# A change to a kernel

A Trainium2 kernel in raw Bass. Each change is traced through the code before it is run; then its result is given, and at the end why.

## The inputs

From the reference program:

~~~python
D_MODEL = 1024
BATCH = 1
SEQ = 128
DEPTH = 2
DEC_BATCH = 1
DEC_SEQ = 256
PAST_LEN = 128
GRID_W = 64
N_HEADS = 8
N_KV_HEADS = 4
HEAD_DIM = 64
KV_GROUP = N_HEADS // N_KV_HEADS
ROPE_THETA = 10000.0
Q_BLOCK = 128
ATTN_Q_W = N_HEADS * HEAD_DIM
ATTN_KV_W = N_KV_HEADS * HEAD_DIM
GMLP_GROUPS = 4
GMLP_CHUNK = 128
GMLP_GROUP_W = 128
GMLP_W = GMLP_GROUPS * GMLP_GROUP_W
DN_HEADS = 4
DN_DK = 128
DN_DV = 128
DN_W = DN_HEADS * DN_DV
DN_CHUNK = 64
CONV_K = 5
N_DIR = 2
N_BRANCH = 3
BRANCH_W = 512
IN_SIZES = (ATTN_Q_W, ATTN_KV_W, ATTN_KV_W, GMLP_W, GMLP_W, 3 * DN_W, N_DIR * DN_HEADS, N_DIR * DN_HEADS, DN_W, N_BRANCH * D_MODEL)
IN_W = sum(IN_SIZES)
FFN_DIM = 2816
N_EXPERTS = 8
TOP_K = 2
EXPERT_DIM = 1408
N_MOD = 6
EPS = 1e-6
kernel_name = 'hybrid_diffusion_prefix_trunk_step'
~~~

The reference program's inputs, by name, type and shape:

~~~text
x_prompt: float32 [1, 128, 1024]
x_sample: float32 [1, 256, 1024]
cache_attn_k: float32 [1, 2, 128, 4, 64]
cache_attn_v: float32 [1, 2, 128, 4, 64]
state_delta: float32 [1, 2, 2, 4, 128, 128]
c: float32 [1, 1024]
c_ctx: float32 [1024]
ada_w: float32 [2, 1024, 6144]
ada_b: float32 [2, 6144]
norms: float32 [2, 4, 1024]
w_in: float32 [2, 1024, 7184]
qk_norm: float32 [2, 2, 64]
gmlp_norm: float32 [2, 512]
gmlp_ws: float32 [2, 4, 128, 128]
gmlp_bs: float32 [2, 4, 128]
dn_conv: float32 [2, 5, 1536]
dn_a_log: float32 [2, 2, 4]
dn_dt_bias: float32 [2, 2, 4]
dn_norm: float32 [2, 128]
w_branch: float32 [2, 3, 512, 1024]
w_out: float32 [2, 1024, 1024]
ffn_w_gate: float32 [1, 1024, 2816]
ffn_w_up: float32 [1, 1024, 2816]
ffn_w_down: float32 [1, 2816, 1024]
moe_router: float32 [1, 1024, 8]
moe_w_gate: float32 [1, 8, 1024, 1408]
moe_w_up: float32 [1, 8, 1024, 1408]
moe_w_down: float32 [1, 8, 1408, 1024]
~~~

## The kernel

This version passes the check below. Parts that the changes do not touch are left out, as marked.

~~~python
import math
from contextlib import ExitStack
import numpy as np
import concourse.bass as bass
from concourse import mybir
F32 = mybir.dt.float32
F32R = mybir.dt.float32r
BF16 = mybir.dt.bfloat16
U32 = mybir.dt.uint32
I32 = mybir.dt.int32
ALU = mybir.AluOpType
ACT = mybir.ActivationFunctionType
AX = mybir.AxisListType
P = 128
D = 1024
KT = D // P
DEPTH = 2
CTX, LAT = 128, 256
TOK = CTX + LAT
# ... lines 20 to 22 left out
DNH, DK = 4, 128
CHUNK = 64
CONV_K = 5
# ... lines 26 to 41 left out
    at = [expert_at(item, side) for item, side in BY_RANK]
# ... lines 43 to 47 left out
FG, FE = FFN // P, ED // P
# ... lines 49 to 51 left out
CROW = CTX + LAT + 4 * (CONV_K // 2)
COUT = CROW - (CONV_K - 1)
LAT0 = CTX + 4
SEG = ((0, 0, CTX), (1, CTX, TOK))
T_QKV, T_BA, T_A, T_BT, T_UV, T_G, T_Z = 0, 12, 13, 19, 20, 26, 50
# ... lines 57 to 125 left out
def build(nc, cst_d, x_prompt, x_sample, cache_k, cache_v, state_in, c, c_ctx, ada_w, ada_b, norms, w_in, qk_norm,
# ... lines 127 to 129 left out
    with ctx:
# ... lines 131 to 143 left out
        GT = sb_at("gates", 24 * TOK)
        CV = sb_at("conv", 12 * COUT)
        KK_ = sb("ktok", NT * 512)
# ... lines 147 to 161 left out
        dsq = v3(GT[:, 12 * CROW:12 * CROW + 8 * COUT], 8)
        cv = v3(CV[:, :], 12)
# ... lines 164 to 166 left out
        ident, inclL, inclU, same, ones = (cst[:, i * P:(i + 1) * P] for i in range(5))
# ... lines 168 to 177 left out
        HQ = [slice(32 * g, 32 * (g + 1)) for g in range(DNH)]
# ... lines 179 to 232 left out
        hT_hi = v3(upper("hT_hi", "work", 7168, KT * TOK)[:, :], KT)
        hT_lo = v3(upper("hT_lo", "hT", 0, KT * TOK)[:, :], KT)
        granules = upper("w_gran", "work", 3072, SLOT)[:, :].rearrange("p (g k n) -> p g k n", g=4, k=KT)
        ba_hi, ba_lo = (v3(x, KT) for x in (lambda b: (b[:, 0:P], b[:, P:2 * P]))(upper("ba_split", "oT", 4352, 2 * P)))
# ... lines 237 to 270 left out
        before, item = v3(route[:, 2 * P:2 * P + NE * NE], NE), route[:, 2 * P + NE * NE:2 * P + NE * NE + NI]
# ... lines 272 to 320 left out
        baT = KK_[0:16, 1024:1024 + TOK]
# ... lines 322 to 324 left out
        banks = ctx.enter_context(nc.psum_tensor("bank", [P, 8 * 512], F32))
        B = [banks[:, 512 * i:512 * (i + 1)] for i in range(8)]
# ... lines 327 to 329 left out
        S = {n: sem(n) for n in PER}
# ... lines 331 to 369 left out
        def after(v):
# ... lines 371 to 384 left out
        def wait(eng, name, layer, n):
            if PER[name] * layer + n > 0:
                eng.wait_ge(S[name], PER[name] * layer + n)
        def linker(eng, step):
            n = [0]
            def link(ins):
                n[0] += 1
                ins.then_inc(step, 1)
                eng.wait_ge(step, n[0])
# ... lines 394 to 398 left out
        for layer, at in enumerate(ADA_AT):
# ... lines 400 to 406 left out
        M_GU, M_DN, M_SLOT = 6, 4, 5
# ... lines 408 to 416 left out
        def wblock(layer, i, m, split=False):
            s0 = slot(at_ring("w", layer, i)) * SLOT
            return v3((ringS if split else ring)[:, s0:s0 + SLOT], KT)[:, :, P * m:P * (m + 1)]
        def raw_unit(layer, i, split=False):
# ... lines 421 to 434 left out
        def feature_bank(n):
            return B[(n if n < T_G else n + 1) % 2]
# ... lines 437 to 448 left out
        def freed(eng, unit):
# ... lines 450 to 454 left out
            elif kind in ("w", "w_hi"):
                layer, i = at
                if i < 14:
                    wait(eng, "proj_mm", layer, WIN_END[i])
# ... lines 459 to 564 left out
        def m_lower(eng, op, j, h, i, done):
            eng.wait_ge(mw_hi, M_IT * i + parts_to(j) + h + 1)
            op.tensor_tensor(m_half(m_place(j, visit_of(i), True), j, h), m_half(m_place(j, visit_of(i)), j, h), m_half(w_upper[j % 2], j, h).bitcast(F32),
                             ALU.subtract).then_inc(done, 1)
# ... lines 569 to 582 left out
        def _(sp):
            def load(unit, dst, src):
                sp.dma_start(dst, src).then_inc(s_slot[slot(unit)], 16)
# ... lines 586 to 588 left out
            for u, (kind, *at) in enumerate(order):
# ... lines 590 to 601 left out
                if kind == "w" and at[1] == 9:
                    sp.wait_ge(s_zero, at[0] + 1)
                    sp.dma_start((xslots, yslots)[at[0]].rearrange("(i p) n -> p i n", p=P),
                                 RX[:, 6144:7168].unsqueeze(1).to_broadcast([P, NI, D])).then_inc(zero_out, 16)
# ... lines 606 to 673 left out
            for j in range(M_SLOT, M_GU + M_DN):
                place_free(0, j)
                moe_load(None, j, 0)
                if j == M_SLOT + 3:
                    for done in moved:
                        sp.wait_ge(done, 32)
# ... lines 680 to 711 left out
            for t in range(NT):
                sp.wait_ge(xo_ev, t + 1)
                dst = y_prompt[0] if t == 0 else y_sample[0, (t - 1) * P:t * P, :]
                sp.dma_start(dst, yrow[0][:, t]).then_inc(y_out, 16)
            sp.wait_ge(y_out, 16 * NT)
        @block.gpsimd
        def _(pool):
            link = linker(pool, pool_step)
            def bc(ap, n):
                return ap.unsqueeze(2).to_broadcast([ap.shape[0], ap.shape[1], n])
# ... lines 722 to 731 left out
            for layer in range(DEPTH):
# ... lines 733 to 736 left out
                for dst, src in ((v3(baw, KT), w_in[layer, :, C_BA:C_BA + 16].rearrange("(k p) n -> p k n", p=P)),
# ... lines 738 to 742 left out
                    pool.dma_start(dst, src).then_inc(lw_in, 16)
# ... lines 744 to 756 left out
                nc.gpsimd.tensor_tensor(ba_lo, v3(baw, KT), ba_hi.bitcast(F32), ALU.subtract).then_inc(S["p_lo"], 1)
# ... lines 758 to 770 left out
                for pair in range(3):
# ... lines 772 to 782 left out
                    for d in range(2):
                        t = TILE[pair][d]
                        wait(pool, "d_e", layer, 4 * pair + 3 + d)
                        nc.gpsimd.tensor_tensor(D_QEG[d], D_QEG[d], cv[:, 0:4, TCOL[t]:TCOL[t] + P], ALU.mult)
                    for s in range(1, LAST + 1):
                        for d in range(2):
# ... lines 789 to 792 left out
                            nc.gpsimd.tensor_tensor(D_C[d], D_M[d], lm[:, s, d].unsqueeze(1).to_broadcast([P, DNH, CHUNK]),
# ... lines 794 to 816 left out
            for done in moved:
                pool.wait_ge(done, 32)
# ... lines 819 to 835 left out
        def _(pe):
            mm = nc.tensor.matmul
            def tr(out, in_):
                return nc.tensor.transpose(out, in_, ident)
# ... lines 840 to 865 left out
            def keep_warm(b, n, t=0):
                for _ in range(n):
                    mm(B[b][:, t * P:(t + 1) * P], ident, ident, start=True, stop=True)
            def ada_quads(units, b, between=()):
                for i, n in enumerate(units):
                    if i < len(between):
                        keep_warm(7, between[i])
# ... lines 873 to 875 left out
            def turn_x(layer, idx, between=None, ks=range(KT)):
                for k in ks:
                    if k == 4 and between:
                        between()
# ... lines 880 to 888 left out
            def gain_row(layer, a, g, half, b):
                for k in range(4):
                    last = mm(B[b][:, k * P:(k + 1) * P], mod[:, layer, a, 4 * half + k, g:g + 1].to_broadcast([P, P]), ident,
                              start=True, stop=True)
                last.then_inc(S["gr_mm"], 1)
            def bank_free(layer, n):
                wait(pe, "proj_ev", layer, n - 1)
            def feature_step(layer, n, i, m, k):
                out, hi, lo = feature_bank(n)[:, 0:TOK], upper_block(layer, i, m)[:, k], wblock(layer, i, m, True)[:, k]
                mm(out, hi, hT_hi[:, k], start=k == 0, stop=False)
                mm(out, hi, hT_lo[:, k], start=False, stop=False)
# ... lines 900 to 912 stand in the diff
                    keep_warm(1, 6)
                wait(pe, "p_lo" if n else "v_lo", layer, lo_n(n // 4, n % 4) + 1)
                for k in range(KT):
# ... lines 916 to 925 stand in the diff
                        hi = [granules[:, 2 * g:2 * g + 2, k] for k in range(KT)]
                    else:
                        s0 = slot(at_ring("w_hi", layer, i)) * SLOT
                        hi = [v3(ringS[:, s0:s0 + SLOT], KT)[:, k, 256 * g:256 * (g + 1)] for k in range(KT)]
# ... lines 930 to 937 stand in the diff
                            wait(pe, "proj_ev", layer, T_UV)
                        elif g == 0 and n < T_G:
                            wait(pe, "proj_ev", layer, n + t - 2 if n < T_BT else n if t == 2 else n + t - 5)
                        out = B[token_bank(n + t)][:, 256 * g:256 * (g + 1)]
                        ts = slice(t * P, (t + 1) * P)
                        for k in range(KT):
                            mm(out, hT_hi[:, k, ts], hi[k], start=k == 0, stop=False)
                            mm(out, hT_lo[:, k, ts], hi[k], start=False, stop=False)
# ... lines 946 to 951 stand in the diff
                        between()
            for layer in range(DEPTH):
                at = ADA_AT[layer]
                def unit(i):
                    return at_ring("w", layer, i)
                if layer == 0:
                    pe.wait_ge(sc_ok, 1)
                    turn_x(layer, 0, ks=range(4))
# ... lines 960 to 967 left out
                        ada_turn(ADA_AT[0]["n4"], 7, ada_buf)
                        keep_warm(1, 5)
                    turn_x(layer, 0, n4_turn)
                for n in range(12):
                    feature_tile(layer, n)
                    for q, u in enumerate(at["p"]):
                        if n == P_AT[q]:
                            for half in range(2):
# ... lines 976 to 981 stand in the diff
                    wait(pe, "dsq", layer, 1)
                    for i in range(2):
                        for h in range(DNH):
                            last = mm(B[2 + i][HQ[h], 0:COUT], ones[:, 0:32], dsq[:, DNH * i + h], start=True, stop=True)
                    last.then_inc(S["dst"], 1)
                token_tiles(layer, T_A + 3, 4, row_sums)
                wait(pe, "proj_ev", layer, T_A + 1)
                for t in range(NT):
# ... lines 990 to 1002 stand in the diff
                    for t in range(NT):
                        c0 = 32 * t
                        mm(B[7][:, c0:c0 + 4], inclU, gg[:, t, 0:4], start=True, stop=True)
                        mm(B[7][:, c0 + 4:c0 + 8], inclL, gg[:, t, 4:8], start=True, stop=True)
                        mm(B[7][:, c0 + 8:c0 + 16], same, gg[:, t], start=True, stop=True)
                        last = mm(B[7][:, c0 + 16:c0 + 32], ones, gm[:, t].rearrange("p c n -> p (c n)"), start=True, stop=True)
                    last.then_inc(S["gc_mm"], 1)
                token_tiles(layer, T_UV + 3, 6, decay_sums)
                wait(pe, "qkn", layer, 9)
                for i, j0 in ((0, 8), (1, 4)):
                    for t in range(NT):
                        b = 2 + 3 * i + t
                        if b == 4:
                            wait(pe, "proj_ev", layer, T_UV + 6)
                        if b == 7:
                            wait(pe, "gc_v", layer, 1)
                        for h in range(DNH):
                            last = tr(B[b][:, h * P:(h + 1) * P], cv[:, j0 + h, TCOL[t]:TCOL[t] + P])
# ... lines 1021 to 1055 left out
                def at_step(i):
                    t, j = divmod(i, 4)
                    return t, j // 2, j % 2, P if t == 0 else TOK
# ... lines 1059 to 1096 left out
                wait(pe, "proj_ev", layer, T_UV + 6)
# ... lines 1098 to 1107 left out
                def fill(pair, spot):
                    units = dict(FILL)[spot]
                    for i in range(nfill[0], nfill[0] + units):
                        n, k = divmod(i, KT)
                        if k == 0:
                            wait(pe, "v_lo", layer, 13 + n + 1)
                            bank_free(layer, T_G + n)
# ... lines 1115 to 1117 left out
                def lanes(bank, lhsT, rhs):
                    for first in range(2):
                        for h in range(DNH):
# ... lines 1121 to 1124 left out
                def crossed(bank, lhsT, rhs):
                    for h in range(DNH):
# ... lines 1127 to 1130 left out
                eye2 = [eyeP.unsqueeze(1).to_broadcast([P, DNH, CHUNK])] * 2
                keep_warm(2, 2)
                wait(pe, "at_o", layer, 3)
                for pair in range(3):
                    fill(pair, "head")
                    dn_ada = at[("d0", "d1")[pair]] if pair < 2 else ()
                    for n in dn_ada:
                        bank_free(layer, T_G + 8 * pair + 1)
# ... lines 1139 to 1142 left out
                    for d in range(2):
                        t = TILE[pair][d]
                        for h in range(DNH):
                            last = mm(B[2 + 3 * d][:, h * P:(h + 1) * P], gg[:, t, 4 * d + h:4 * d + h + 1].to_broadcast([P, P]),
                                      inclU if d == 0 else inclL, start=True, stop=True)
                        last.then_inc(S["d_x"], 1)
                    for half, j0 in ((0, 4), (1, 0)):
                        for d in range(2):
                            for h in range(DNH):
                                for c in range(2):
                                    c0 = TCOL[TILE[pair][d]] + CHUNK * c
                                    last = mm(lane_bank(3, d, half)[CH[c], h], cv[:, 4 + h, c0:c0 + CHUNK], cv[:, j0 + h, c0:c0 + CHUNK],
# ... lines 1155 to 1184 left out
                    for x in range(2):
                        for h in range(DNH):
# ... lines 1187 to 1190 left out
                    for x in range(2):
                        for h in range(DNH):
# ... lines 1193 to 1197 left out
                    for step in range(2):
                        n = 2 * pair + step
                        rows_of = [CH[step], CH[1 - step]]
                        wait(pe, "d_uwe", layer, 2 * pair + 2)
                        if step:
# ... lines 1203 to 1205 left out
                        for h in range(DNH):
                            for d in range(2):
                                r = rows_of[d]
                                last = mm(B[2 + 3 * d][r, h * P:(h + 1) * P], D_KW[d][:, h, r], state[:, d, h], start=False, stop=h == DNH - 1)
                        last.then_inc(S["s_ws"], 1)
                        wait(pe, "d_kd", layer, 2 * pair + 2)
                        for h in range(DNH):
# ... lines 1213 to 1216 left out
                        fill(pair, f"ws{step}")
                        wait(pe, "s_vn", layer, n + 1)
                        for h in range(DNH):
# ... lines 1220 to 1223 left out
                        for h in range(DNH):
                            for d in range(2):
                                r = rows_of[d]
                                last = mm(B[3 + 3 * d][r, h * P:(h + 1) * P], D_QK[d][r, h], D_VN[d][r, h], start=False, stop=h == DNH - 1)
                        last.then_inc(S["s_o"], 1)
                        if step == 0:
                            fill(pair, "so0")
                assert nfill[0] == 24 * KT
                wait(pe, "proj_ev", layer, T_Z)
                token_tiles(layer, T_Z, 13)
                ada_quads(at["oc"], 6)
                for t in range(NT):
                    wait(pe, "oc_v", layer, t + 2)
                    for h in range(DNH):
# ... lines 1238 to 1241 left out
                for m in range(8):
# ... lines 1243 to 1250 left out
                    for b in range(3):
                        out = B[2 + 3 * (m % 2) + b][:, 0:TOK]
# ... lines 1253 to 1315 left out
                def gate_up(j, it=None):
                    first = 2 * j + (2 * FF_LOOP * it if it is not None else 0)
                    parts = [(v3(hi, KT), v3(lo, KT)) for _, hi, lo in ff_parts(j)]
                    for n in range(4):
                        r, g = divmod(n, 2) if j else (n % 2, n // 2)
                        done, used = ((gu_g, gu_s), (gu_u, gu_h))[g]
# ... lines 1322 to 1326 left out
                        split_product(B[2 * g + r][:, 0:TOK], lambda k: hi[:, k, r * P:(r + 1) * P],
                                      lambda k: lo[:, k, r * P:(r + 1) * P], hT_hi, hT_lo, KT,
                                      h_ready if (j, r, g) == (0, 0, 0) and it is None else None).then_inc(done, 1)
# ... lines 1330 to 1361 left out
                else:
                    for k in range(KT):
                        wait(pe, "h_d" if k % 2 else "h_a", layer, 4 + k // 2 + 1)
                        last = mm(B[6][ADA_M * (k % 4):ADA_M * (k % 4 + 1), 0:TOK], rtw[:, NE * k:NE * k + ADA_M], hT[:, k], start=k < 4, stop=k >= 4)
# ... lines 1366 to 1374 left out
                    for t in range(NT):
                        last = mm(B[6][:, TOK + NE * t:TOK + NE * (t + 1)], lrow[:, t * P:(t + 1) * P], quarter_sum, start=True, stop=True)
# ... lines 1377 to 1431 left out
                    def side_turn(s, b):
                        pe.wait_ge(side_g, gated(s, b))
                        for m in range(2):
                            part = CH[0] if P * m >= side_cols(b, 1) else slice(0, P)
                            n = part.stop
                            last = nc.tensor.transpose(side_bank(s)[:, P * m:P * m + n], side_h[s % 2][part, P * m:P * (m + 1)], ident[part, 0:n])
# ... lines 1438 to 1453 left out
                    def main_slot(j, i):
                        outs = [B[x][:, 0:b_width(j // 2)] for x in GU_BANK[j // 2]] if j < M_GU else [B[x][:, :] for x in OUT_BANK]
                        x_hi, x_lo, n_k, done = (xg_hi, xg_lo, KT, mg_mm) if j < M_GU else (ehid_hi, ehid_lo, FE, dn_mm)
                        for h in parts_of(j):
                            m_split(pe, j, h, i)
                            product(outs, j, h, visit_of(i), x_hi, x_lo, n_k).then_inc(done, 1)
                    def main_visit(i, v=None):
# ... lines 1461 to 1479 left out
                        for j in range(M_GU, M_GU + M_DN):
# ... lines 1481 to 1484 left out
                            if v is not None and j >= M_GU + 2 and pair_next(v):
                                side_slot(after(v), j - M_GU - 2)
                    def pair_visit(i, v):
                        a, c = VISITS[v][1], VISITS[v + 1][1]
                        for j in range(M_GU + M_DN):
# ... lines 1490 to 1518 left out
                            elif j == 8:
                                if pair_next(v):
                                    side_slot(after(v), 0)
                                side_slot(v + 1, 8)
                                side_slot(v + 1, 9)
                            elif pair_next(v):
                                side_slot(after(v), 1)
# ... lines 1526 to 1542 left out
        def _(act):
            go = nc.scalar.activation
            link = linker(act, act_step)
            def copy(out, in_):
                return go(out, in_, ACT.Copy)
# ... lines 1548 to 1558 left out
            def row_copies(layer, idx, qs, bank):
                for q in qs:
                    wait(act, "gr_mm", layer, 4 * idx + q + 1)
                    copy(gain_rows[idx][:, q // 2, 512 * (q % 2):512 * (q % 2 + 1)], B[bank[q]][:, :]).then_inc(S["gr_ev"], 1)
            def h_upper(layer, idx, split=True, between=None):
                act.wait_ge(mod_ok, 4 * layer + 2 * idx + 1)
                for k in range(0, KT, 2):
                    if k == 2 and between:
                        between()
# ... lines 1568 to 1572 left out
                    if split:
                        for i, made in enumerate(("h_a", "h_d")):
                            wait(act, made, layer, 4 * idx + k // 2 + 1)
                            copy(hT_hi[:, k + i], hT[:, k + i]).then_inc(S["h_hi"], 1)
            def upper_w(layer, i, m):
# ... lines 1578 to 1582 left out
                if 4 <= q < 16:
                    wait(act, "proj_mm", layer, q - 3)
                elif 16 <= q < 28 and m < 2:
                    wait(act, "half_mm", layer, i - 3)
                elif 16 <= q < 28:
                    wait(act, "proj_mm", layer, (T_A + 3, T_A + 6, T_UV + 3)[i - 4])
                copy(upper_block(layer, i, m), wblock(layer, i, m)).then_inc(S["w_up"], 1)
            def ff_upper(j, it=None, only=slice(0, 2)):
# ... lines 1591 to 1593 left out
                for raw, hi, _ in ff_parts(j)[only]:
                    copy(hi, raw).then_inc(w_hi, 1)
            def ada_copy(units, b, buf):
                act.wait_ge(ada_mm, units[-1] + 1)
                copy(buf[:, 0:512], B[b][:, :]).then_inc(ada_ev, 1)
            for layer in range(DEPTH):
                at = ADA_AT[layer]
                def evac(n, out, func=ACT.Copy, width=512):
                    wait(act, "proj_mm", layer, n + 1)
                    src = B[token_bank(n)] if T_A <= n < T_G or n >= T_Z else feature_bank(n)
                    go(out, src[:, 0:width], func).then_inc(S["proj_ev"], 1)
# ... lines 1605 to 1609 left out
                if layer == 0:
                    h_upper(layer, 0, between=lambda: upper_w(0, 0, 0))
# ... lines 1612 to 1618 left out
                act.wait_ge(lw_in, 16 * (7 + 6 * layer))
                copy(ba_hi, v3(baw, KT)).then_inc(S["w_up"], 1)
                wait(act, "pads", layer, 1)
                for j in range(12):
                    wait(act, "proj_mm", layer, j + 1)
                    copy(pre[:, j, 2:2 + CTX], feature_bank(j)[:, 0:CTX])
                    copy(pre[:, j, CTX + 6:CTX + 6 + LAT], feature_bank(j)[:, CTX:TOK]).then_inc(S["proj_ev"], 1)
                    upper_w(layer, (j + 4) // 4, j % 4)
# ... lines 1627 to 1633 stand in the diff
                for t in range(NT):
                    wait(act, "proj_mm", layer, T_A + t + 1)
                    for a in range(2):
                        src = B[token_bank(T_A + t)][:, 256 * a:256 * a + 256].rearrange("p (b c d) -> p b c d", b=2, c=2)
                        dst = qkv[:, t, 256 * a:256 * a + 256].rearrange("p (c b d) -> p b c d", b=2, c=2)
                        last = copy(dst, src)
                    last.then_inc(S["proj_ev"], 1)
                    if t == 2:
# ... lines 1642 to 1644 left out
                    go(CV[:, 4 * t * COUT:4 * (t + 1) * COUT], CV[:, 4 * t * COUT:4 * (t + 1) * COUT], ACT.Silu).then_inc(S["silu"], 1)
                wait(act, "silu", layer, 3)
                go(GT[:, 12 * CROW:12 * CROW + 8 * COUT], CV[:, 0:8 * COUT], ACT.Square).then_inc(S["dsq"], 1)
                for m in range(2):
                    upper_w(layer, 5, m)
                wait(act, "dst", layer, 1)
                go(dsq[:, 0], B[2][:, 0:COUT], ACT.Sqrt, bias=eps128, scale=float(DK))
                go(dsq[:, 1], B[3][:, 0:COUT], ACT.Sqrt, bias=eps1).then_inc(S["droot"], 1)
                for t in range(NT):
                    evac(T_A + 3 + t, qkv[:, t, 512:1024])
                wait(act, "proj_mm", layer, T_BT + 1)
                copy(ba, v3(B[0][:, 0:48], NT)).then_inc(S["proj_ev"], 1)
                for m in range(2, 4):
                    upper_w(layer, 5, m)
                wait(act, "proj_ev", layer, T_BT + 1)
# ... lines 1660 to 1671 left out
                for t in range(NT):
                    evac(T_UV + t, uB[:, t], ACT.Gelu_apprx_tanh)
                for m in range(2, 4):
                    upper_w(layer, 6, m)
                for t in range(NT):
                    evac(T_UV + 3 + t, vB[:, t], ACT.Gelu_apprx_tanh)
                wait(act, "proj_ev", layer, T_UV + 6)
                wait(act, "qkn", layer, 9)
# ... lines 1680 to 1687 left out
                for i in range(6):
                    wait(act, "kvt_mm", layer, i + 1)
                    dst = vtok[:, i] if i < 3 else ktok[:, i - 3]
                    copy(dst, v3(B[2 + i][:, :], 4)).then_inc(S["kvt_ev"], 1)
                for i in range(6):
# ... lines 1693 to 1695 left out
                    elif i < 5:
                        copy(kTt[:, :, 256 * (i - 3):256 * (i - 2)], v3(B[2 + i][:, :], 2)).then_inc(S["tr_ev"], 1)
                    else:
                        copy(wsT, B[7][:, :]).then_inc(S["tr_ev"], 1)
                for t in range(NT):
                    wait(act, "b_t", layer, t + 1)
                    copy(oT[:, 1, :, t * P:(t + 1) * P], v3(B[5 + t][:, :], 4)).then_inc(S["b_ev"], 1)
                n_at = 4 * NT
                for i in range(n_at + 4):
                    if i < n_at:
                        t, j = divmod(i, 4)
                        w = P if t == 0 else TOK
# ... lines 1708 to 1717 left out
                    if 1 <= i <= n_at:
                        j = i - 1
                        w = P if j < 4 else TOK
# ... lines 1721 to 1723 left out
                        copy(PTb[:, j % 2, :, 0:w], two(6, w)).then_inc(S["at_pt"], 1)
                    if i >= 7 and i % 4 == 3:
                        t = i // 4 - 1
                        wait(act, "at_ot", layer, t + 1)
                        copy(oT[:, 0, :, t * P:(t + 1) * P], v3(B[t % 2][:, :], 4)).then_inc(S["at_o"], 1)
                ngate, nup = [0], [3]
                def gates_of(pair, spot):
                    while ngate[0] < filled(pair, spot):
                        evac(T_G + ngate[0], gates[:, ngate[0]], width=TOK)
# ... lines 1733 to 1736 left out
                for pair in range(3):
# ... lines 1738 to 1747 left out
                    for s in range(1, LAST + 1):
                        wait(act, "d_w", layer, 5 * pair + s)
                        for x in range(2):
                            copy(D_VT[x], lane_bank(2, x)).then_inc(S["d_we"], 1)
# ... lines 1752 to 1754 left out
                    for half in range(2):
                        copy(D_KWs[:, :, :, CH[half]], kw_bank(half)).then_inc(S["d_uwe"], 1)
# ... lines 1757 to 1765 left out
                for t in range(NT):
                    wait(act, "oc_mm", layer, 3)
                    copy(oT[:, 2, :, t * P:(t + 1) * P], v3(B[2 + t][:, :], 4)).then_inc(S["oc_ev"], 1)
                wait(act, "proj_ev", layer, T_Z)
# ... lines 1770 to 1772 left out
                def split_unit(i):
# ... lines 1774 to 1776 left out
                    copy(wb_hi[(i - 15) % 2], raw_unit(layer, i)).then_inc(S["o_up"], 1)
                def split_out(name):
# ... lines 1779 to 1781 left out
                    copy(wo_upper(name), raw_unit(layer, i)[:, k0:k1]).then_inc(S["o_up"], 1)
                def split_merged(m):
                    wait(act, "br_ev", layer, m + 1)
                    copy(merged_hi[:, m], merged[:, m]).then_inc(S["o_up"], 1)
                sigmoids(0)
                wait(act, "oc_ev", layer, 3)
                for b in range(3):
                    copy(o_hi[:, 4 * b:4 * b + 4], oT[:, b]).then_inc(S["o_up"], 1)
# ... lines 1790 to 1818 left out
                def silu(idx, r, later):
# ... lines 1820 to 1822 left out
                    go(sgb[:, r], B[r][:, 0:TOK], ACT.Silu).then_inc(gu_s, 1)
# ... lines 1824 to 1846 left out
                else:
# ... lines 1848 to 1853 left out
                    for n in range(2 * NT):
                        copy(h2tok[:, n // 2, 512 * (n % 2):512 * (n % 2 + 1)], B[H_BANK[n]][:, :]).then_inc(ht_ev, 1)
# ... lines 1856 to 1859 left out
                    def gathered(i):
                        for half in range(2):
                            act.wait_ge(ga_mm, 2 * i + half + 1)
                            copy(xg_hi[:, 4 * half:4 * half + 4], v3(B[4 + half][:, :], 4)).then_inc(ga_ev, 1)
                    def hidden_upper(b, i):
                        act.wait_ge(th_mm, M_BLK * i + b + 1)
                        n = b_width(b) // P
                        copy(ehid_hi[:, 4 * b:4 * b + n], v3(B[TURN_BANK[b]][:, 0:n * P], n)).then_inc(hh_ok, 1)
# ... lines 1868 to 1875 left out
                    def out_half(half, i):
                        act.wait_ge(dn_mm, D_IT * i + D_IT)
                        copy(ytok[:, 512 * half:512 * (half + 1)], B[OUT_BANK[half]][:, :]).then_inc(yt_ok, 1)
                    def side_rows(s):
                        act.wait_ge(side_t, turned("rows", s))
                        copy(side_x[:, 0:4], v3(B[ROWS_AT[0]][:, :], 4))
                        copy(side_x[:, 4:8], v3(B[ROWS_AT[1]][:, :], 4)).then_inc(side_u, 1)
# ... lines 1883 to 1887 left out
                    def side_copy(s, b):
                        act.wait_ge(side_t, turned(s, b))
                        out, turned_b = side_ht[s % 2][:, 4 * b:], v3(side_bank(s)[:, 0:2 * P], 2)
                        for y in range(2):
                            n = side_cols(b, y) // P
                            last = copy(out[:, 2 * y:2 * y + n], turned_b[:, 0:n, SIDE * y:SIDE * (y + 1)])
                        last.then_inc(side_u, 1)
                    def side_outs(s):
# ... lines 1896 to 1898 left out
                        copy(side_y[s % 2], B[SIDE_DOWN[s % 2]][:, :]).then_inc(side_yt, 1)
# ... lines 1900 to 1985 left out
            for q, b in enumerate((0, 1, 5, 7)):
                wait(act, "gr_mm", DEPTH - 1, 4 + q + 1)
                copy(grow[:, q // 2, 512 * (q % 2):512 * (q % 2 + 1)], B[b][:, :]).then_inc(S["gr_ev"], 1)
# ... lines 1989 to 2002 left out
        def _(dve):
# ... lines 2004 to 2011 left out
            def bc(ap, n):
                return ap.unsqueeze(2).to_broadcast([ap.shape[0], ap.shape[1], n])
# ... lines 2014 to 2018 left out
            def ada_take(units, b):
# ... lines 2020 to 2022 left out
                dst = mod[:, layer].rearrange("p a k s -> p (a k) s")[:, 4 * i0:4 * (i0 + n_u)].rearrange("p (u m) s -> p u m s", u=n_u)
                bias = adab[:, layer, 4 * i0:4 * (i0 + n_u)].rearrange("p (u m) -> p u m", u=n_u).unsqueeze(3).to_broadcast([P, n_u, 4, 2])
                v.tensor_tensor(dst, B[b][:, 0:8 * n_u].rearrange("p (m u s) -> p u m s", m=4, u=n_u), bias, ALU.add).then_inc(ada_cp, 1)
# ... lines 2026 to 2037 left out
            def x_diag(layer, idx, t):
                wait(dve, "x_rt", layer, NT * idx + t + 1)
                link(v.reciprocal(xss[:, t:t + 1], xss[:, t:t + 1]))
                v.tensor_scalar(diag[:, t], ident, xss[:, t:t + 1], None, ALU.mult).then_inc(S["x_dg"], 1)
            def h_lower(layer, idx, split=True, between=None):
                def lower_h(k):
                    wait(dve, "h_hi", layer, KT * idx + k + 1)
                    v.tensor_tensor(hT_lo[:, k], hT[:, k], hT_hi[:, k].bitcast(F32), ALU.subtract).then_inc(S["h_v"], 1)
                dve.wait_ge(mod_ok, 4 * layer + 2 * idx + 1)
                for k in range(1, KT, 2):
# ... lines 2048 to 2056 left out
                    if k == 1 and between:
                        between()
                if split:
                    lower_h(KT - 1)
            for layer in range(DEPTH):
# ... lines 2062 to 2073 left out
                if layer == 0:
                    h_lower(layer, 0, between=lambda: lower_block(0, 0))
# ... lines 2076 to 2081 left out
                for j in range(12):
                    wait(dve, "proj_ev", layer, j + 1)
                    w = cwT[:, layer, :, j]
                    link(v.tensor_scalar(cv[:, j], pre[:, j, 0:COUT], w[:, 0:1], None, ALU.mult))
                    for k in range(1, CONV_K):
                        ins = v.scalar_tensor_tensor(cv[:, j], pre[:, j, k:k + COUT], w[:, k:k + 1], cv[:, j], ALU.mult, ALU.add)
                        if k < CONV_K - 1:
                            link(ins)
                    ins.then_inc(S["conv"], 1)
                    if j - 1 == P_AT[len(at["p"]) - 1]:
                        ada_take(at["p"], 2)
                nlow = [0]
                def lower_gates(count):
                    while nlow[0] < count:
                        lower_block(7 + nlow[0] // 4, nlow[0] % 4)
                        nlow[0] += 1
                for q in range(16, 22):
# ... lines 2099 to 2107 stand in the diff
                dve.wait_ge(lw_in, 16 * (7 + 6 * layer))
# ... lines 2109 to 2114 stand in the diff
                v.tensor_scalar(gm[:, :, 0], gg, chsel[:, 0:1], None, ALU.mult)
                v.tensor_scalar(gm[:, :, 1], gg, chsel[:, 1:2], None, ALU.mult).then_inc(S["g_ok"], 1)
                wait(dve, "a_rt", layer, 1)
                link(v.reciprocal(ass, ass))
                qk = qkv[:, :, 0:768].rearrange("p t (h d) -> p t h d", d=HD)
                link(v.tensor_tensor(qk, qk, v3(ass, NT).unsqueeze(3).to_broadcast([P, NT, 12, HD]), ALU.mult))
                for t in range(NT):
                    q2 = qkv[:, t, 0:768].rearrange("p (h d) -> p h d", d=HD)
                    v.tensor_tensor(q2[:, 0:8], q2[:, 0:8], qkgain[:, 0:64].unsqueeze(1).to_broadcast([P, 8, HD]), ALU.mult)
                    last = v.tensor_tensor(q2[:, 8:12], q2[:, 8:12], qkgain[:, 64:128].unsqueeze(1).to_broadcast([P, 4, HD]), ALU.mult)
# ... lines 2125 to 2130 stand in the diff
                    cos, sin = (rope[:, t - 1, f].unsqueeze(1).to_broadcast([P, 12, 2, HD // 4]) for f in range(2))
                    for o, x, f in ((rt[0], x1, cos), (rt[1], x2, sin), (rt[2], x1, sin), (rt[3], x2, cos)):
                        last = v.tensor_tensor(o, x, f, ALU.mult)
                    link(last)
                    v.tensor_tensor(x1, rt[0], rt[1], ALU.subtract)
                    last = v.tensor_tensor(x2, rt[2], rt[3], ALU.add)
                    if t == 1:
                        link(last)
# ... lines 2139 to 2161 left out
                for i in range(n_at + 3):
                    if i < n_at:
                        w = P if i < 4 else TOK
# ... lines 2165 to 2178 left out
                for pair in range(3):
# ... lines 2180 to 2185 left out
                    for d in range(2):
                        v.tensor_tensor(D_QK[d], D_VT[d], inclB[:, d].unsqueeze(1).to_broadcast([P, DNH, CHUNK]), ALU.min)
# ... lines 2188 to 2199 left out
                    eye, rows_mask = (x.unsqueeze(1).to_broadcast([P, DNH, CHUNK]) for x in (eyeP, lm_rows))
                    wait(dve, "d_mt", layer, pair + 1)
                    for d in range(2):
                        last = v.tensor_tensor(D_U[d], lane_bank(4, d), lm[:, 0, 1 - d].unsqueeze(1).to_broadcast([P, DNH, CHUNK]), ALU.mult)
# ... lines 2204 to 2226 left out
                    for step in range(2):
                        n = 2 * pair + step
                        rows_of = [CH[step], CH[1 - step]]
# ... lines 2230 to 2246 left out
                        if step == 0:
# ... lines 2248 to 2262 left out
                link(v.tensor_tensor(o12, o12, dngain[:, :].unsqueeze(1).to_broadcast([P, 12, DK]), ALU.mult))
                for t in range(NT):
                    wait(dve, "proj_ev", layer, T_Z + t + 1)
# ... lines 2266 to 2277 left out
                def merge(m):
                    if m % 2 == 0:
                        wait(dve, "gsig", layer, m // 2 + 1)
                    for b in range(3):
                        wait(dve, "br_mm", layer, 3 * m + b + 1)
                        last = v.tensor_tensor(btmp[b], B[2 + 3 * (m % 2) + b][:, 0:TOK], gates[:, 8 * b + m], ALU.mult)
# ... lines 2284 to 2325 left out
                def hidden(idx, r):
# ... lines 2327 to 2329 left out
                    v.tensor_tensor(hidf[:, r], B[2 + r][:, 0:TOK], sgb[:, r], ALU.mult).then_inc(gu_f, 1)
# ... lines 2331 to 2358 left out
                else:
# ... lines 2360 to 2365 left out
                    v.tensor_reduce(quarter_sum, ident.rearrange("p (g r) -> p r g", g=4)[:, 0:NE], AX.X, ALU.add)
# ... lines 2367 to 2369 left out
                    v.tensor_copy(lrow, B[6][:, 0:TOK]).then_inc(route_ok, 1)
                    dve.wait_ge(rl_mm, 2)
                    lg = v3(t1.rearrange("p t n -> p (t n)"), NT)
                    link(v.tensor_copy(lg, v3(B[6][:, TOK:TOK + NT * NE], NT)))
# ... lines 2374 to 2380 left out
                    for j, pk in enumerate(picks):
                        last = v.tensor_tensor(pk, iota8.unsqueeze(1).to_broadcast([P, NT, NE]), bc(i8f[:, j::8], NE), ALU.is_equal)
# ... lines 2383 to 2388 left out
                    v.tensor_tensor(esel, slot1.unsqueeze(1).to_broadcast([P, NT, SLOTS]), bc(rank[:, :, 0], SLOTS),
                                    ALU.is_equal).then_inc(route_ok, 1)
                    link(v.tensor_copy(cnt, B[6][:, 56:64]))
                    def choose_items():
                        link(v.scalar_tensor_tensor(key, cnt, float(NE), iota8, ALU.mult, ALU.subtract))
                        link(v.tensor_scalar(key[:, 0:1], key[:, 0:1], float(2 * NE * TOK), None, ALU.add))
                        link(v.tensor_tensor(tri8, key.unsqueeze(1).to_broadcast([P, NE, NE]), bc(key, NE), ALU.is_gt))
# ... lines 2396 to 2574 left out
~~~

## The check

Each version is built for the chip and then run in the instruction-level simulator with its race detector on. The run must end, and the outputs must be finite and agree with the reference within bounds. A version can fail by a data race, a semaphore race, a deadlock, NaN or inf, wrong values, a read of memory that it has not written, or a refusal by the build. The simulator fills memory that was never written with NaN and refuses most reads of bytes that still belong to an earlier tile. The race detector takes semaphore waits and drains, with what follows from them, as order. Queue order serves between TensorE's matmuls and transposes, except in the row-tile case below; on another engine it does not order a compute instruction's write after an earlier compute instruction's read, whatever the distance. It also counts as data races, when nothing orders them, two engines on one PSUM bank and 32-partition quadrant, reads included; two matmuls from different row tiles of one tiling mode into one bank and quadrant; and two Pool instructions in which different Q7 cores both read or both write the same 16 partitions, the cores being counted from each operand's start partition. A wait on an engine's compute instruction covers its earlier compute instructions. Most reads of SBUF or PSUM bytes last written under another tensor's name are refused, padding included.

## Change 1, to the kernel above

~~~diff
--- before.py
+++ after.py
@@ -900,13 +900,6 @@
                 last = mm(out, lo, hT_hi[:, k], start=False, stop=k == KT - 1)
                 if k == KT - 1:
                     last.then_inc(S["proj_mm"], 1)
-            def ba_step(layer, k):
-                out = B[3][0:16, 0:TOK]
-                mm(out, ba_hi[:, k], hT_hi[:, k], start=k == 0, stop=False)
-                mm(out, ba_hi[:, k], hT_lo[:, k], start=False, stop=False)
-                last = mm(out, ba_lo[:, k], hT_hi[:, k], start=False, stop=k == KT - 1)
-                if k == KT - 1:
-                    last.then_inc(S["proj_mm"], 1)
             def feature_tile(layer, n):
                 bank_free(layer, n)
                 if layer == 0 and n == 1:
@@ -916,10 +909,7 @@
                     if n == 0:
                         wait(pe, "h_v", layer, k + 1)
                     feature_step(layer, n, n // 4, n % 4, k)
-                    done = KT * (n - 9) + k + 1
-                    if done > 0 and done % 3 == 0:
-                        ba_step(layer, done // 3 - 1)
-            def token_tiles(layer, n, i, between=None):
+            def token_tiles(layer, n, i, between=None, after=()):
                 for g in range(2):
                     wait(pe, "v_lo" if 4 <= i < 7 else "p_lo", layer, lo_n(i, 2 * g + 1) + 1)
                     if i < 7:
@@ -930,8 +920,8 @@
                     s0 = slot(at_ring("w", layer, i)) * SLOT
                     lo = v3(ringS[:, s0:s0 + SLOT], KT)[:, :, 256 * g:256 * (g + 1)]
                     for t in range(NT):
-                        if g == 0 and n == T_A:
-                            wait(pe, "proj_ev", layer, T_A + t - 2)
+                        if g == 0 and T_A <= n < T_A + 3:
+                            wait(pe, "proj_ev", layer, T_A)
                         elif g == 0 and n == T_Z and t == NT - 1:
                             wait(pe, "s_or", layer, 6)
                         elif g == 0 and n == T_UV and t == 0:
@@ -946,6 +936,8 @@
                             last = mm(out, hT_hi[:, k, ts], lo[:, k], start=False, stop=k == KT - 1)
                         if g == 1:
                             last.then_inc(S["proj_mm"], 1)
+                        for step in [x for at, x in after if at == (g, t)]:
+                            step()
                     if g == 0 and i < 7:
                         last.then_inc(S["half_mm"], 1)
                     if g == 0 and between:
@@ -976,6 +968,13 @@
                                 ada_quad(u, half, 2)
                         elif n == P_AT[q] + 1 and u == at["p"][-1]:
                             ada_turn(at["p"], 2, KK_)
+                bank_free(layer, T_BA)
+                out = feature_bank(T_BA)[0:16, 0:TOK]
+                for k in range(KT):
+                    mm(out, ba_hi[:, k], hT_hi[:, k], start=k == 0, stop=False)
+                    mm(out, ba_hi[:, k], hT_lo[:, k], start=False, stop=False)
+                    last = mm(out, ba_lo[:, k], hT_hi[:, k], start=False, stop=k == KT - 1)
+                last.then_inc(S["proj_mm"], 1)
                 token_tiles(layer, T_A, 3)
                 def row_sums():
                     pe.wait_ge(ada_cp, set_end(at["p"]))
@@ -990,13 +989,15 @@
                     last = nc.tensor.transpose(B[0][:, 16 * t:16 * (t + 1)], baT[:, t * P:(t + 1) * P], ident[0:16, 0:16])
                 last.then_inc(S["proj_mm"], 1)
                 wait(pe, "qkn", layer, 1)
-                for j in range(8):
-                    if j >= 3:
-                        wait(pe, "qkn", layer, j - 1)
-                    r = HQ[j % DNH]
-                    mm(B[(2, 3, 7)[j % 3]][:, 0:COUT], ident[r, r.start:r.start + 1].to_broadcast([32, P]), dsq[r, j // DNH],
-                       start=True, stop=True).then_inc(S["dst"], 1)
-                token_tiles(layer, T_UV, 5)
+                def spread(js):
+                    for j in js:
+                        if j >= 3:
+                            wait(pe, "qkn", layer, j - 1)
+                        r = HQ[j % DNH]
+                        mm(B[(2, 3, 7)[j % 3]][:, 0:COUT], ident[r, r.start:r.start + 1].to_broadcast([32, P]), dsq[r, j // DNH],
+                           start=True, stop=True).then_inc(S["dst"], 1)
+                spread((0, 1, 2))
+                token_tiles(layer, T_UV, 5, None, (((0, 0), lambda: spread((3, 4, 5))), ((1, 0), lambda: spread((6, 7)))))
                 def decay_sums():
                     wait(pe, "g_ok", layer, 1)
                     wait(pe, "qkn", layer, 9)
@@ -1627,7 +1628,7 @@
                     if j == P_AT[len(at["p"]) - 1]:
                         ada_copy(at["p"], 2, KK_)
                 wait(act, "proj_mm", layer, T_BA + 1)
-                copy(baT, B[3][0:16, 0:TOK]).then_inc(S["proj_ev"], 1)
+                copy(baT, feature_bank(T_BA)[0:16, 0:TOK]).then_inc(S["proj_ev"], 1)
                 act.wait_ge(parked, 16 * (layer + 1))
                 for m in range(2):
                     upper_w(layer, 4, m)
@@ -2099,9 +2100,11 @@
                     lower_block(q // 4, q % 4)
                 wait(dve, "droot", layer, 1)
                 v.reciprocal(dsq[:, 0:2], dsq[:, 0:2]).then_inc(S["qkn"], 1)
-                for j in range(8):
-                    wait(dve, "dst", layer, j + 2)
-                    v.tensor_tensor(cv[:, j], cv[:, j], B[(2, 3, 7)[j % 3]][:, 0:COUT], ALU.mult).then_inc(S["qkn"], 1)
+                def normed(js):
+                    for j in js:
+                        wait(dve, "dst", layer, j + 2)
+                        v.tensor_tensor(cv[:, j], cv[:, j], B[(2, 3, 7)[j % 3]][:, 0:COUT], ALU.mult).then_inc(S["qkn"], 1)
+                normed((0, 1, 2))
                 lower_block(5, 2)
                 lower_block(5, 3)
                 wait(dve, "proj_ev", layer, T_BT + 1)
@@ -2109,6 +2112,7 @@
                 note(v.tensor_tensor(t1, ba[:, :, 8:16], dtb.unsqueeze(1).to_broadcast([P, NT, 8]), ALU.add), "ba_v", layer, 1)
                 wait(dve, "a_sq", layer, 1)
                 v.tensor_reduce(ass, asq.rearrange("p t (h d) -> p (t h) d", d=HD), AX.X, ALU.add).then_inc(S["a_ss"], 1)
+                normed((3, 4, 5))
                 wait(dve, "ba_l", layer, 1)
                 link(v.scalar_tensor_tensor(gg, t1, 0.0, t2, ALU.max, ALU.add))
                 link(v.scalar_tensor_tensor(gg, gg, -1.0, expa.unsqueeze(1).to_broadcast([P, NT, 8]), ALU.mult, ALU.mult))
@@ -2125,6 +2129,7 @@
                 link(last)
                 lower_block(6, 0)
                 lower_block(6, 1)
+                normed((6, 7))
                 for t in (1, 2):
                     q5 = qkv[:, t, 0:768].rearrange("p (h a f q) -> p h a f q", h=12, a=2, f=2)
                     x1, x2 = q5[:, :, :, 0], q5[:, :, :, 1]
~~~

### Trace

**Step 1. The hunks in order.**
- PE: `ba_step` goes. It wrote `B[3][0:16, 0:TOK]` and incremented `proj_mm` once.
- PE: `feature_tile` loses its interleaved BA steps. `token_tiles` gains `after`, a list of callables keyed by `(g, t)`.
- PE: for n = 13, the per-tile waits `T_A + t - 2` (11, 12, 13) become `T_A` (13) for each t.
- PE: BA is now one block after tile 11, in `feature_bank(T_BA)`, behind `bank_free(layer, T_BA)`.
- PE: the eight spreads (banks 2, 3, 7; semaphores `dst`, `qkn`) split into 0-2 before T_UV, 3-5 after its (0,0), and 6-7 after its (1,0).
- ACT: the copy into `baT` reads the new bank.
- DVE: the eight multiplies split into `normed` 0-2, 3-5 (after `a_ss`) and 6-7 (after `lower_block(6, 1)`).

**Step 2. BA's bank.** `feature_bank(12)` is `B[12 % 2]` = B[0]. Its previous user is tile 10. `bank_free` waits `proj_ev` 11, which is tiles 0 to 10 evacuated. Tile 11 lies in B[1]. ACT's copy of tile 10 is therefore complete before the first BA matmul. `start=k == 0` clears quadrant 0 of B[0] only, and nothing else is open there.

**Step 3. BA's operands and count.** Does `ba_lo` exist in time? BA formerly began in tile 9, behind `p_lo` at `lo_n(2, 1) + 1`. It now follows tile 11, behind `lo_n(2, 3) + 1`, a later point of the same counter. `ba_hi` is an input of the `ba_lo` subtraction, so the Pool increment covers it too. `proj_mm` reaches 12 at tile 11's last matmul and 13 at BA's, as before, since the old final step (done = 24) came after tile 11's increment. ACT waits `T_BA + 1` = 13.

**Step 4. First token tiles.** `token_bank` is left out. Tiles 13, 14 and 15 used to wait for 11, 12 and 13; all now wait for 13. Every feature tile and BA are evacuated by then, so a tile in B[0] or B[1] is covered. Can 13 be reached? ACT evacuates 0 to 11, runs `upper_w` for unit 3 (q = 12 to 15, waits `proj_mm` 9 to 12), then copies BA. None of the printed waits needs tile 13. The BT transposes into B[0] wait for `proj_ev` 14, beyond BA's copy.

**Step 5. B[3].** Its BA reader disappears. The `row_sums` matmuls in B[2] and B[3] and their two Sqrt reads remain joined by `dst` 1 and `droot`, followed by the reciprocal that gives `qkn` 1, which PE awaits before spreads.

**Step 6. Spread and multiply counts.** `dst` is 1 after the sums and j + 2 after spread j; `normed` waits exactly j + 2. `qkn` is 1 after the reciprocal and j + 2 after multiply j. Spread 3 waits 2 (j = 0 has left bank 2). Spread 5 waits 4 (j = 2 has left bank 7). Spread 6 waits 5 (j = 3, bank 2), and spread 7 waits 6 (j = 4, bank 3). The different row tiles reusing one bank are separated by these waits. Each count has one incrementing engine.

**Step 7. Is there a cycle?** PE at T_UV g=0 needs `v_lo` for (5,1), made in the q = 16..21 loop before `normed`, and `proj_ev` 20. After t=0, spreads 3-5 need `qkn` at most 4, supplied by `normed((0, 1, 2))`. DVE then passes (5,2), (5,3), `proj_ev` 20 and `a_sq`, and waits `dst` 5 to 7, which PE has issued. PE g=1 needs `v_lo` for (5,3), ahead of that on DVE. Spreads 6-7 need `qkn` 5 and 6, from `normed((3, 4, 5))`. DVE's 6-7 waits `dst` 8 and 9. Before it, `lower_block(6, 0)` needs ACT's upper part, which waits `half_mm` 3, incremented at the end of T_UV g=0, before spread 6. `decay_sums` waits `qkn` 9, after T_UV is complete. The order closes on printed lines. A new dependence is T_UV g=1 on `a_sq`, whose producer is left out.

**Step 8. Token banks against spread banks.** Could a T_UV tile share bank 2, 3 or 7 with a live spread? In the version before, T_UV g=0 waited for `proj_ev` and `v_lo` (5,1) only, while DVE could still read spreads 5, 6 and 7 from banks 7, 2 and 3. Sharing would have been a conflict there, so tiles 20 to 22 lie elsewhere. For tiles 23 to 25, `v_lo` (6,1) once implied all eight multiplies and now implies only j up to 5. That exposes banks 2 and 3. The transposes into b = 2 and 3 follow without a `proj_ev` T_UV + 6 wait, which stands only at `if b == 4`. Tiles 23 to 25 are thus not in 2 or 3. Bank 7 is protected by j = 5 preceding (6,0), and `decay_sums` by `qkn` 9.

**Step 9. `dsq` lifetime.** Spreads 6 and 7 read `dsq[:, 1]`, GT columns 4704 + 388 = 5092 to 5479. Formerly any wait on `proj_mm` 21 covered those reads. Now tile 20's increment comes before `step()`, and ACT's Gelu into `uB[:, 0]` may run beside spreads 6-7. If `uB` overlapped these columns, this would be a race. The address of `uB` is left out. DVE also writes `gg`, `gm` and `qkv` before `dst` 9; `qkv` was filled by ACT before the spreads, so it cannot overlap live `dsq`. The rope temporaries `rt` printed are written after `normed((6, 7))`, hence after `dst` 9.

**Step 10. `cv` and names.** Its PE readers wait `qkn` 9, and ACT waits 9 as well. `after` shadows an outer function only inside `token_tiles`. The comprehension's `at` is local to it. The lambdas run at once within the same layer. Operand shapes and engines are unchanged.

**Step 11. Weighing.** No printed line yields a fault. The riskiest new access is spreads 6-7 reading `dsq[:, 1]` beside the `uB` evacuation, which rests on an unseen address. Next is T_UV g=1 depending on `a_sq`. The PSUM reuse closes on `wait(pe, "qkn", layer, j - 1)` and BA on `bank_free(layer, T_BA)`. The forecast is a pass, with a data race as the leading alternative.

Verdict before the run: it passes the check (chance of passing: 74 in 100).

### Result

The version passed the check. It also gave the right result on a Trainium2 chip.

## Why change 1 passed

A near version failed with a data race:

~~~text
PsumBankConflict: PSUM bank conflict (core 0): Activation READ(bank) and the earlier PE WRITE(bank) both use PSUM bank 0, partitions 0-31, and nothing orders them: the earlier instruction is PE instruction #437 and engine Activation is only synchronized with PE instructions through #433.
Prior Instruction I-1865 :  PE Matmult out=[dt.float32@bank_set:[[4096, 128], [1, 256]]] in=[dt.float32r@w_gran_52_set+128:[[4096, 128], [1024, 2], [1, 128]], dt.float32r@hT_hi_50_set+384:[[3072, 128], [1, 128]]] start_tensor_calc=False stop_tensor_calc=False tile_size=(128, 128) tile_position=(0, 0) 
[cut]
~~~

From that version to this one:

~~~diff
--- before.py
+++ after.py
@@ -921,6 +921,6 @@
                     lo = v3(ringS[:, s0:s0 + SLOT], KT)[:, :, 256 * g:256 * (g + 1)]
                     for t in range(NT):
-                        if g == 0 and n == T_A:
-                            wait(pe, "proj_ev", layer, T_A + t - 2)
+                        if g == 0 and T_A <= n < T_A + 3:
+                            wait(pe, "proj_ev", layer, T_A)
                         elif g == 0 and n == T_Z and t == NT - 1:
                             wait(pe, "s_or", layer, 6)
~~~

BA now fills `feature_bank(T_BA)`, which is B[0], just before `token_tiles(layer, T_A, 3)`. ACT reads it with `copy(baT, feature_bank(T_BA)[0:16, 0:TOK])`, and only that copy raises `proj_ev` to 13.

In the near version the first token tile waited for `T_A + t - 2` = 11. That covers features 0 to 10, but not BA. The message shows the result: a PE matmul from `w_gran` and `hT_hi` writes bank 0, partitions 0-31, unordered with an Activation read. Offset 384 in `hT_hi` is k = 1, tile 0, and the output is 256 columns wide, so this is the first token tile at g = 0. The message does not print the Activation instruction, but the counts name it. The k = 0 step issues three matmuls, so #437, the first of k = 1, is the fourth after #433. That makes #433 the last BA matmul, which the BA copy waits for.

The passing version waits for `T_A` = 13 before every t. BA and all twelve feature tiles have then left their banks. ACT can reach 13 without a token tile, since its earlier printed waits stop at `proj_mm` 13, which BA itself supplies.

The deciding rule is the checker's, and the Trainium skill's PSUM page agrees: two engines may not use one bank and quadrant unordered. The moved spreads also hold: each reuse of banks 2, 3 and 7 waits `qkn` j - 1, three multiplies behind.

The trace in hindsight. The forecast was right. Step 4 decided it: the wait of 11 became 13, so a tile in B[0] follows BA's copy. Step 11 ranked `dsq` beside `uB` as riskiest instead of this reuse.

Step 9 is false at "`qkv` was filled by ACT before the spreads": `evac(T_A + 3 + t, qkv[:, t, 512:1024])` comes after `droot`, and spreads 0 to 2 wait only for `qkn` 1, so that half may be written beside them.

The token banks in steps 4 and 8, `uB`'s address in step 9 and the `a_sq` producer in step 7 rested on left-out lines. The pass settles the `uB` overlap and the `a_sq` cycle for the checker; the message places the first token tile in bank 0.

To carry over. When an accumulation moves into a PSUM bank shared with the following tiles, recount the next writer's wait so that it covers the new occupant's evacuation, and not just the previous one's.
